# A change to a kernel

A Trainium2 kernel in raw Bass. Each change is traced through the code before it is run; then its result is given, and at the end why.

## The inputs

From the reference program:

~~~python
D_MODEL = 1024
BATCH = 1
SEQ = 512
DEPTH = 1
PLE_DIM = 256
ATTN_WIDTH = D_MODEL // 2
DIFF_HEADS = 4
DIFF_HEAD_DIM = ATTN_WIDTH // DIFF_HEADS // 2
CONV_WIDTH = D_MODEL // 2
CONV_KERNEL = 31
N_EXPERTS = 32
TOP_K = 4
EXPERT_FF = D_MODEL
SWIGLU_ALPHA = 1.702
SWIGLU_LIMIT = 7.0
Q_BLOCK = 128
MOE_BLOCK = 128
EPS = 1e-5
IN_COLS = 3 * ATTN_WIDTH + 2 * CONV_WIDTH + 2 * D_MODEL
kernel_name = "hybrid_diffattn_conformer_moe_ple"
_drawn_inputs = setup_inputs
def setup_inputs(seed: int = 0) -> dict:
    key = jax.random.key(seed)
    ks = iter(jax.random.split(key, 32))
    def nrm(shape, fan_in):
        return jax.random.normal(next(ks), shape, jnp.float32) * (fan_in ** -0.5)
    def gain(shape):
        return 1.0 + 0.02 * jax.random.normal(next(ks), shape, jnp.float32)
    def small(shape, s=0.02):
        return s * jax.random.normal(next(ks), shape, jnp.float32)
    L, D, E, F = DEPTH, D_MODEL, N_EXPERTS, EXPERT_FF
    return {
        "x": jax.random.normal(next(ks), (BATCH, SEQ, D), jnp.float32),
        "p": jax.random.normal(next(ks), (DEPTH, BATCH, SEQ, PLE_DIM), jnp.float32),
        "g_mix": gain((L, D)),
        "w_in": nrm((L, D, IN_COLS), D),
        "lambda_q1": small((L, DIFF_HEAD_DIM), 0.1),
        "lambda_k1": small((L, DIFF_HEAD_DIM), 0.1),
        "lambda_q2": small((L, DIFF_HEAD_DIM), 0.1),
        "lambda_k2": small((L, DIFF_HEAD_DIM), 0.1),
        "g_subln": gain((L, 2 * DIFF_HEAD_DIM)),
        "w_attn_out": nrm((L, ATTN_WIDTH, D), ATTN_WIDTH),
        "w_dw": nrm((L, CONV_KERNEL, CONV_WIDTH), CONV_KERNEL),
        "b_dw": small((L, CONV_WIDTH)),
        "g_conv_ln": gain((L, CONV_WIDTH)),
        "b_conv_ln": small((L, CONV_WIDTH)),
        "w_conv_out": nrm((L, CONV_WIDTH, D), CONV_WIDTH),
        "w_o": nrm((L, D, D), D),
        "g_ffn": gain((L, D)),
        "w_router": nrm((L, D, E), D),
        "b_router": small((L, E), 0.01),
        "w_gate_up": nrm((L, E, D, 2 * F), D),
        "b_gate_up": small((L, E, 2 * F)),
        "w_down": nrm((L, E, F, D), F),
        "b_down": small((L, E, D)),
        "w_ple": nrm((L, PLE_DIM, D), PLE_DIM),
        "g_ple": gain((L, D)),
        "w_ple_gate": nrm((L, D, D), D),
        "g_final": gain((D,)),
    }
def setup_inputs(seed=0):
    import zlib
    import numpy as np
    out = dict(_drawn_inputs(seed))
    spreads = {}
    factors = {'b_conv_ln': 3.356,
     'b_gate_up': 6.061,
     'b_down': 6.936,
     'g_ple': 131.88,
     'g_final': 22.187,
     'g_conv_ln': 2.7,
     'g_subln': 2.771}
    for name, (base, spread) in spreads.items():
        noise = np.random.default_rng([zlib.crc32(name.encode()), seed]).standard_normal(out[name].shape)
        drawn = base * np.exp(spread * noise) if base else spread * noise
        out[name] = __import__('jax').numpy.asarray(drawn.astype(out[name].dtype))
    for name, factor in factors.items():
        out[name] = (out[name] * factor).astype(out[name].dtype)
    return out
~~~

## The kernel

This version passes the check below. Parts that the changes do not touch are left out, as marked.

~~~python
from contextlib import ExitStack
# ... lines 2 to 7 stand in the diff
ACT = mybir.ActivationFunctionType
AX_X = mybir.AxisListType.X
P = 128
BANK = 512
EPS = 1e-5
NEG = -1e30
SLOTS = 6
BT = P
def trunk_layer(nc, x, p, g_mix, w_in, lambda_q1, lambda_k1, lambda_q2, lambda_k2, g_subln,
# ... lines 17 to 19 left out
    S, D = x.shape[1], x.shape[2]
    AW = w_attn_out.shape[1]
    CW = w_conv_out.shape[1]
    PLE = p.shape[3]
    E = w_router.shape[2]
    F = w_down.shape[2]
    TAPS = w_dw.shape[1]
    HD = g_subln.shape[1]
    H = AW // HD
    QD = HD // 2
    TOP = 4
    TB = S // P
    KD = D // P
    FT = F // P
    CT = CW // P
    PAD = TAPS - 1
    ZW = S + PAD + 2
    MAXB = S * TOP // BT + E
# ... lines 38 to 43 stand in the diff
    out_t = out.rearrange("a (t q) d -> q (a t) d", q=P)
    u_rows = nc.dram_tensor("u_rows", (S, D), F32, kind="Internal").ap()
    sum_rows = nc.dram_tensor("sum_rows", (S + BT, D), F32, kind="Internal").ap()
# ... lines 47 to 60 left out
    uses = [len([i for i in range(len(dense)) if i % SLOTS == s]) for s in range(SLOTS)]
    with ExitStack() as ctx:
        def sb(name, shape, dt=F32):
            return ctx.enter_context(nc.sbuf_tensor(name, shape, dt))
        def sem(name):
            return ctx.enter_context(nc.semaphore(name))
# ... lines 67 to 77 stand in the diff
        uT = UT[:, :].rearrange("p (k s) -> p k s", k=KD)
# ... lines 79 to 85 stand in the diff
        pple = R1[:, :].rearrange("p (t d) -> p t d", t=TB)
        v_sb = R2[:, 0:2048].rearrange("p (t n) -> p t n", t=TB)
        z = R2[:, 2048:2048 + CT * ZW].rearrange("p (t s) -> p t s", t=CT)
        C0 = 2048 + CT * ZW
        conv = R2[:, C0:C0 + 2048].rearrange("p (t s) -> p t s", t=CT)
        u_tok = R2[:, 0:4096].rearrange("p (t d) -> p t d", t=TB)
        ex = R4[:, 0:2048].rearrange("p (b c k) -> p b c k", b=2, c=2)
        a_T = R4[:, 2048:3072].rearrange("p (b s) -> p b s", b=2)
        sg = R4[:, 3072:5120].rearrange("p (t s) -> p t s", t=4)
        junk = R4[:, 0:D]
# ... lines 96 to 106 stand in the diff
            q0 += n
            return R2[:, q0 - n:q0]
        lg = rt(TB * E).rearrange("p (t e) -> p t e", t=TB)
# ... lines 110 to 115 left out
        oh_j = UT[:, 0:16 * BT].rearrange("p (t k j) -> p t k j", t=TB, k=TOP)
        oh_r = R2[:, 0:16 * 3 * MAXB].rearrange("p (t k a b) -> p t k a b", t=TB, k=TOP, a=3)
        ident = sb("ident", [P, P])
        ones = sb("ones", [P, P])
        before = sb("before", [P, P])
        cmask = sb("cmask", [P, P])
        iota = sb("iota", [P, BT])
        tokid = sb("tokid", [P, TB])
# ... lines 124 to 131 stand in the diff
        rs = sb("rs", [P, TB])
        rr = sb("rr", [P, TB])
        oss = sb("oss", [P, TB, H])
# ... lines 135 to 166 left out
        from_tab = sb("from_tab", [BT, MAXB], I32)
        to_tab = sb("to_tab", [BT, MAXB], I32)
        from_c = sb("from_c", [BT, 1], I32)
        to_c = sb("to_c", [BT, 1], I32)
        gate_c = sb("gate_c", [BT, 1])
# ... lines 172 to 176 left out
        ring_in = [sem(f"ring_in{s}") for s in range(SLOTS)]
# ... lines 178 to 188 left out
        setup_out = sem("setup_out")
# ... lines 190 to 239 left out
        ple_out = sem("ple_out")
        u_stored = sem("u_stored")
        sum_stored = sem("sum_stored")
# ... lines 243 to 250 stand in the diff
        sig_ready = sem("sig_ready")
# ... lines 252 to 258 stand in the diff
        h2_in = sem("h2_in")
        pg = sem("pg")
        pg_sig = sem("pg_sig")
# ... lines 262 to 268 stand in the diff
                      "ple": (ple_mm, 8)}
        block = ctx.enter_context(nc.Block())
        def slot_of(name):
# ... lines 272 to 278 left out
        GUC, DNC = 4, 2
# ... lines 280 to 286 left out
        def chunk_slot(c):
            return flat(ring[:, c, :], 8 if c < GUC else 4)
        @block.sync
        def _(sp):
            sp.dma_start(x_sb, x_t).then_inc(x_in, 16)
            for i, (name, src) in enumerate(dense):
                if i >= SLOTS:
                    sp.wait_ge(*multiplied[dense[i - SLOTS][0]])
                k = src.shape[1]
                n = k * src.shape[2]
                sp.dma_start(flat(slot_of(name)[:, 0:n], k), src).then_inc(ring_in[i % SLOTS], 16)
                if name == "wo1":
                    sp.wait_ge(branch, KD)
                    sp.dma_start(x_sb, x_t).then_inc(x_again, 16)
                if name == "ple":
                    sp.dma_start(p_sb, p_t).then_inc(p_in, 16)
            for c in range(SLOTS):
                lies = max(i for i in range(len(dense)) if i % SLOTS == c)
                sp.wait_ge(*multiplied[dense[lies][0]])
                sp.dma_start(chunk_slot(c), expert_chunk(0, c)).then_inc(ring_in[c], 16)
            sp.wait_ge(tables, 1)
            with sp.Fori(1, E) as e:
# ... lines 309 to 323 stand in the diff
                sp.dma_start(out_t[:, t, :], u_tok[:, t, :]).then_inc(out_stored, 16)
            sp.wait_ge(out_stored, 16 * TB)
        @block.gpsimd
        def _(pool):
            n = 0
            def link(ins):
                nonlocal n
                n += 1
                ins.then_inc(pool_step, 1)
                pool.wait_ge(pool_step, n)
# ... lines 334 to 355 left out
            nc.gpsimd.dma_start(sum_rows[S:S + BT, :], y_sb).then_inc(sum_stored, 16)
            pool.wait_ge(sum_stored, 16)
            pool.wait_ge(base_ready, 2 * TB)
            nc.gpsimd.dma_start(sum_rows[0:S, :].rearrange("(t q) d -> q t d", q=P), x_sb)\
                .then_inc(sum_stored, 16)
            pool.wait_ge(u_stored, 16)
            pool.wait_ge(tables, 1)
            total = pool.value_load(starti[0:1, E:E + 1], min_val=1, max_val=MAXB - 1)
            link(nc.gpsimd.tensor_copy(from_c[:, :], from_tab[:, 0:1]))
# ... lines 365 to 385 stand in the diff
                                             in_=y_sb, in_offset=None, compute_op=ALU.add)\
                    .then_inc(scattered, 16)
                pool.wait_ge(scattered, (b + 1) * 16)
                nc.gpsimd.sem_inc(y_free, 1)
            pool.wait_ge(gathered, (total + 1) * 16)
        @block.scalar
        def _(act):
            n = 0
            def link(ins):
                nonlocal n
                n += 1
                ins.then_inc(act_step, 1)
                act.wait_ge(act_step, n)
            def row(v):
                return v.rearrange("(a n) -> a n", a=1) if len(v.shape) == 1 else v
            def load(dst, src):
                act.dma_start(dst, src).then_inc(small_in, 16)
            act.dma_start(gB[0][:, :], g_mix.to_broadcast([P, D])).then_inc(gains_in[0], 16)
            act.dma_start(gB[1][:, :], g_ffn.to_broadcast([P, D])).then_inc(gains_in[1], 16)
            load(R1[0:TAPS, 0:512], w_dw.rearrange("l j c -> (l j) c"))
# ... lines 406 to 412 stand in the diff
            load(b_rt[:, :], b_router.to_broadcast([P, E]))
            load(w_rt[:, :, :], w_router.rearrange("l (k q) e -> q (l k) e", q=P))
            act.wait_ge(consts, 9)
# ... lines 416 to 418 left out
            nc.scalar.activation(rs[:, :], ss[:, :], ACT.Sqrt, bias=epsc[:, 0:1], scale=1.0 / D)\
                .then_inc(roots, 1)
            for t in range(TB):
                for h in range(2):
                    act.wait_ge(turned, 2 * t + h + 1)
                    nc.scalar.activation(uT[:, 4 * h:4 * h + 4, t * P:(t + 1) * P],
                                         ps[:, 4 + (2 * t + h) % 4, :].rearrange("p (k s) -> p k s", k=4),
                                         ACT.Copy).then_inc(turned_out, 1)
            act.wait_ge(zpad0, 1)
            for i in range(20):
# ... lines 429 to 431 left out
                if j == 0:
                    ins = nc.scalar.activation(z[:, t, PAD:PAD + S], src, ACT.Copy)
                elif j == 1:
# ... lines 435 to 441 stand in the diff
                    ins = nc.scalar.activation(kT[:, t, :], src, ACT.Copy)
                else:
                    ins = nc.scalar.activation(v_sb[:, t, :], src, ACT.Copy)
                ins.then_inc(proj_out, 1)
            nc.scalar.activation(lame[:, :], lam2[:, :], ACT.Exp).then_inc(lam_exp, 1)
            def exps(i):
# ... lines 448 to 451 left out
                for c in range(2):
                    nc.scalar.activation(ex[:, i % 2, c, 0:w], ps[:, 4 + 2 * (i % 2) + c, 0:w], ACT.Exp,
                                         bias=nmx[:, i % 2, c:c + 1],
                                         accum_out=den[:, i % 2, c:c + 1]).then_inc(exped, 1)
            def turned_a(i):
# ... lines 457 to 460 left out
                nc.scalar.activation(a_T[:, i % 2, 0:w], ps[:, i % 2, 0:w], ACT.Copy).then_inc(a_out, 1)
            def results(i):
                h, t = i // TB, i % TB
                act.wait_ge(pv, i + 1)
                nc.scalar.activation(o_tok[:, t, h * HD:(h + 1) * HD], ps[:, 2, (i % 4) * P:(i % 4 + 1) * P],
                                     ACT.Copy).then_inc(o_cp, 1)
# ... lines 467 to 478 left out
            act.wait_ge(conv_c, CT)
# ... lines 480 to 485 left out
            nc.scalar.activation(ors[:, :, :], oss[:, :, :], ACT.Sqrt, bias=epsc[:, 1:2],
                                 scale=1.0 / (HD * (1.0 - LAM_INIT) ** 2)).then_inc(o_root, 1)
            for t in range(CT):
                act.wait_ge(conv_n, t + 1)
                nc.scalar.activation(sg[:, t, :], conv[:, t, :], ACT.Sigmoid,
                                     bias=cvec[:, t, TAPS + 2:TAPS + 3],
                                     scale=cvec[:, t, TAPS + 1:TAPS + 2]).then_inc(conv_ready, 1)
            for h in range(H):
                act.wait_ge(o_turned, h + 1)
                nc.scalar.activation(o_T[:, h, :], ps[:, h, :], ACT.Copy).then_inc(o_out, 1)
# ... lines 496 to 503 left out
            act.wait_ge(m_ready, KD)
            for t in range(TB):
                act.wait_ge(h1_half, 2 * t + 2)
                link(nc.scalar.activation(junk, x_sb[:, t, :], ACT.Square, accum_out=ss[:, t:t + 1]))
                nc.scalar.activation(rs[:, t:t + 1], ss[:, t:t + 1], ACT.Sqrt, bias=epsc[:, 0:1],
                                     scale=1.0 / D).then_inc(roots, 1)
                for h in range(2):
                    act.wait_ge(turned, 8 + 2 * t + h + 1)
                    nc.scalar.activation(uT[:, 4 * h:4 * h + 4, t * P:(t + 1) * P],
                                         ps[:, 4 + (2 * t + h) % 4, :].rearrange("p (k s) -> p k s", k=4),
                                         ACT.Copy).then_inc(turned_out, 1)
            act.dma_start(gB[0][:, :], g_ple.to_broadcast([P, D])).then_inc(gains_in[0], 16)
# ... lines 516 to 521 stand in the diff
                act.wait_ge(ptr, k + 1)
                nc.scalar.activation(pT[:, k, :], ps[:, 2 + k, :], ACT.Copy).then_inc(pT_out, 1)
            for i in range(2 * TB):
                act.wait_ge(ple_mm, i + 1)
                nc.scalar.activation(pple[:, i // 2, (i % 2) * 512:(i % 2 + 1) * 512], ps[:, 4 + i % 2, :],
                                     ACT.Copy).then_inc(ple_out, 1)
# ... lines 528 to 550 stand in the diff
                link(nc.scalar.activation(junk, x_sb[:, t, :], ACT.Square, accum_out=ss[:, t:t + 1]))
            nc.scalar.activation(rs[:, :], ss[:, :], ACT.Sqrt, bias=epsc[:, 0:1], scale=1.0 / D)\
                .then_inc(roots, 1)
            for t in range(TB):
                for h in range(2):
                    act.wait_ge(turned, 16 + 2 * t + h + 1)
                    nc.scalar.activation(uT[:, 4 * h:4 * h + 4, t * P:(t + 1) * P],
                                         ps[:, 4 + (2 * t + h) % 4, :].rearrange("p (k s) -> p k s", k=4),
                                         ACT.Copy).then_inc(turned_out, 1)
            for i in range(2 * TB):
# ... lines 561 to 563 left out
                nc.scalar.activation(sg[:, i % 4, :], ps[:, i % 4, :], ACT.Sigmoid).then_inc(pg_sig, 1)
            for t in range(TB):
                act.wait_ge(h3_half, 2 * t + 2)
                link(nc.scalar.activation(junk, x_sb[:, t, :], ACT.Square, accum_out=ss[:, t:t + 1]))
                nc.scalar.activation(rs[:, t:t + 1], ss[:, t:t + 1], ACT.Sqrt, bias=epsc[:, 0:1],
                                     scale=1.0 / D).then_inc(roots, 1)
        @block.vector
        def _(dve):
            n = 0
            def link(ins):
                nonlocal n
                n += 1
                ins.then_inc(dve_step, 1)
                dve.wait_ge(dve_step, n)
            def norm(src, dst, g):
                for t in range(TB):
                    nc.vector.scalar_tensor_tensor(dst[:, t, :], src[:, t, :], rr[:, t:t + 1], g[:, :],
                                                   ALU.mult, ALU.mult).then_inc(normed, 1)
            dve.wait_ge(roots, 1)
            dve.wait_ge(gains_in[0], 16)
            link(nc.vector.reciprocal(rr[:, :], rs[:, :]))
            norm(x_sb, x_sb, gB[0])
# ... lines 586 to 593 stand in the diff
            for t in range(CT):
# ... lines 595 to 601 stand in the diff
                                        cvec[:, t, TAPS:TAPS + 1], ALU.mult, ALU.add).then_inc(conv_tap, 1)
            with dve.Fori(1, TAPS) as j:
                for t in range(CT):
                    dve.wait_ge(conv_tap, j * CT + (t + 1 - CT))
                    nc.vector.scalar_tensor_tensor(conv[:, t, :], z[:, t, bass.ds(j, S)],
                                                   cvec[:, t, bass.ds(j, 1)], conv[:, t, :],
                                                   ALU.mult, ALU.add).then_inc(conv_tap, 1)
            dve.wait_ge(conv_tap, TAPS * CT)
# ... lines 610 to 623 left out
            def mix(i):
# ... lines 625 to 630 left out
                nc.vector.scalar_tensor_tensor(ex[:, b, 0, 0:w], ex[:, b, 1, 0:w], nrl[:, b:b + 1],
                                               ex[:, b, 0, 0:w], ALU.mult, ALU.add).then_inc(mixed, 1)
# ... lines 633 to 646 left out
            for t in range(CT):
                nc.vector.tensor_tensor(conv[:, t, :], conv[:, t, :], ex[:, 0, 1, :], ALU.mult).then_inc(conv_n, 1)
# ... lines 649 to 655 left out
            for t in range(CT):
# ... lines 657 to 659 left out
                nc.vector.tensor_tensor(conv[:, t, :], conv[:, t, :], sg[:, t, :], ALU.mult).then_inc(conv_out, 1)
            for k in range(KD):
# ... lines 662 to 666 left out
                nc.vector.tensor_tensor(mT[:, k, :], mT[:, k, :], sg[:, k % 2, :], ALU.add).then_inc(m_ready, 1)
            dve.wait_ge(x_again, 16)
            dve.wait_ge(gains_in[1], 16)
            for t in range(TB):
                for h in range(2):
# ... lines 672 to 674 left out
                    nc.vector.tensor_tensor(xs, xs, ps[:, i % 4, :], ALU.add).then_inc(h1_half, 1)
                dve.wait_ge(roots, 1 + t + 1)
                link(nc.vector.reciprocal(rr[:, t:t + 1], rs[:, t:t + 1]))
                nc.vector.scalar_tensor_tensor(u_tok[:, t, :], x_sb[:, t, :], rr[:, t:t + 1], gB[1][:, :],
                                               ALU.mult, ALU.mult).then_inc(normed, 1)
# ... lines 680 to 732 left out
            link(nc.vector.tensor_tensor(oh_j.rearrange("p t k j -> p (t k) j"),
                                         iota[:, :].unsqueeze(1).to_broadcast([P, nj, BT]),
                                         slf[:, 0, :].unsqueeze(2).to_broadcast([P, nj, BT]), ALU.is_equal))
            link(nc.vector.tensor_tensor(oh_r[:, :, :, 2, :].rearrange("p t k b -> p (t k) b"),
                                         iota[:, 0:MAXB].unsqueeze(1).to_broadcast([P, nj, MAXB]),
                                         slf[:, 1, :].unsqueeze(2).to_broadcast([P, nj, MAXB]), ALU.is_equal))
            link(nc.vector.tensor_tensor(oh_r[:, :, :, 1, :].rearrange("p t k b -> p (t k) b"),
                                         oh_r[:, :, :, 2, :].rearrange("p t k b -> p (t k) b"),
                                         gate[:, :, :].rearrange("p t k -> p (t k)").unsqueeze(2)
                                         .to_broadcast([P, nj, MAXB]), ALU.mult))
# ... lines 743 to 748 stand in the diff
            link(nc.vector.tensor_copy(gate_tab[:, :], tab[:, 1, :]))
            link(nc.vector.tensor_scalar(inval, tab[:, 2, :], -1.0, 1.0, ALU.mult, ALU.add))
            link(nc.vector.scalar_tensor_tensor(tabf[:, 1, :], inval, spare[:, 0:1], tabf[:, 0, :],
                                                ALU.mult, ALU.add))
            link(nc.vector.tensor_copy(from_tab[:, :], tabf[:, 0, :]))
            nc.vector.tensor_copy(to_tab[:, :], tabf[:, 1, :]).then_inc(tables, 1)
            for i in range(2 * TB):
                dve.wait_ge(bdn, i + 1)
# ... lines 757 to 791 stand in the diff
            norm(x_sb, u_tok, gB[0])
            dve.wait_ge(gains_in[1], 32)
            for i in range(2 * TB):
# ... lines 795 to 797 left out
                link(nc.vector.tensor_tensor(sg[:, i % 4, :], sg[:, i % 4, :], pple[:, t, sl], ALU.mult))
                nc.vector.tensor_tensor(x_sb[:, t, sl], x_sb[:, t, sl], sg[:, i % 4, :], ALU.add)\
                    .then_inc(h3_half, 1)
            for t in range(TB):
# ... lines 802 to 804 left out
                nc.vector.scalar_tensor_tensor(u_tok[:, t, :], x_sb[:, t, :], rr[:, t:t + 1], gB[1][:, :],
                                               ALU.mult, ALU.mult).then_inc(out_ready, 1)
        @block.tensor
        def _(pe):
            def mm(o, a, b, start, stop, **kw):
                return nc.tensor.matmul(o, a, b, start=start, stop=stop, **kw)
            def arrived(name):
                i = at[name]
                pe.wait_ge(ring_in[i % SLOTS], 16 * (i // SLOTS + 1))
            def turn_rows(src, i):
                t, h = i // 2, i % 2
                for k in range(4):
                    last = nc.tensor.transpose(ps[:, 4 + i % 4, k * P:(k + 1) * P],
                                               src[:, t, (4 * h + k) * P:(4 * h + k + 1) * P], ident[:, :])
                last.then_inc(turned, 1)
            def weights(name, k):
                n = 8 if k == KD else k
                return flat(slot_of(name)[:, 0:n * (4096 // n)], n)
# ... lines 823 to 834 stand in the diff
                    pe.wait_ge(normed, i // 2 + 1)
                if i >= 4:
# ... lines 837 to 843 stand in the diff
                    arrived(name)
                if i >= 4:
                    pe.wait_ge(proj_out, i - 3)
                w = weights(name, KD)
                for k in range(KD):
                    cs = slice((i % 4) * P, (i % 4 + 1) * P)
                    if name == "v":
                        last = mm(ps[:, i % 4, :], uT[:, k, cs], w[:, k, :], k == 0, k == KD - 1)
# ... lines 852 to 883 left out
            for i in range(NI + 2):
                if i < NI:
                    score(i)
                if i == 2:
                    pe.wait_ge(conv_tap, TAPS * CT)
# ... lines 889 to 895 left out
            pe.wait_ge(conv_sq, CT)
# ... lines 897 to 919 left out
            for k in range(KD):
# ... lines 921 to 925 left out
                if k == 0:
                    pe.wait_ge(o_out, H)
                    pe.wait_ge(conv_out, CT)
# ... lines 929 to 951 left out
            pe.wait_ge(m_ready, KD)
# ... lines 953 to 1001 left out
            for i in range(2 * TB):
# ... lines 1003 to 1005 left out
                mm(ps[:, 2 + h, :], gdT[:, t * P:(t + 1) * P], b_dn[:, h * 512:(h + 1) * 512], True, True)\
# ... lines 1007 to 1010 left out
            def turn_x():
                for k in range(KD):
# ... lines 1013 to 1055 stand in the diff
                if i >= 4:
                    pe.wait_ge(turned_out, 16 + i - 3)
                turn_rows(u_tok, i)
            pe.wait_ge(turned_out, 24)
            for i in range(2 * TB):
                t, h = i // 2, i % 2
                if i < 2:
                    pe.wait_ge(ring_in[h], 16 * (uses[h] + E + 1))
# ... lines 1064 to 1087 left out
~~~

## The check

Each version is built for the chip and then run in the instruction-level simulator with its race detector on. The run must end, and the outputs must be finite and agree with the reference within bounds. A version can fail by a data race, a semaphore race, a deadlock, NaN or inf, wrong values, a read of memory that it has not written, or a refusal by the build. The simulator fills memory that was never written with NaN and refuses most reads of bytes that still belong to an earlier tile. The race detector takes semaphore waits and drains, with what follows from them, as order. Queue order serves between TensorE's matmuls and transposes, except in the row-tile case below; on another engine it does not order a compute instruction's write after an earlier compute instruction's read, whatever the distance. It also counts as data races, when nothing orders them, two engines on one PSUM bank and 32-partition quadrant, reads included; two matmuls from different row tiles of one tiling mode into one bank and quadrant; and two Pool instructions in which different Q7 cores both read or both write the same 16 partitions, the cores being counted from each operand's start partition. A wait on an engine's compute instruction covers its earlier compute instructions. Most reads of SBUF or PSUM bytes last written under another tensor's name are refused, padding included.

## Change 1, to the kernel above

~~~diff
--- before.py
+++ after.py
@@ -2,6 +2,7 @@
 import concourse.bass as bass
 from concourse import mybir
 F32 = mybir.dt.float32
+F32R = mybir.dt.float32r
 I32 = mybir.dt.int32
 U32 = mybir.dt.uint32
 ALU = mybir.AluOpType
@@ -38,6 +39,7 @@
     SCALE = float(QD) ** -0.5
     LAM_INIT = 0.2
     ALPHA, LIMIT = 1.702, 7.0
+    NB, KP = 4, 2
     assert (S, D, AW, CW, E, F, H) == (512, 1024, 512, 512, 32, 1024, 4) and TB == 4
     x_t = x.rearrange("a (t q) d -> q (a t) d", q=P)
     p_t = p.rearrange("l a (t q) d -> q (l a t) d", q=P)
@@ -67,11 +69,15 @@
         ps = ctx.enter_context(nc.psum_tensor("ps", [P, 8, BANK], F32))
         ring = sb("ring", [P, SLOTS, 4096])
         X = sb("X", [P, TB * D])
-        UT = sb("UT", [P, KD * S])
         R1 = sb("R1", [P, 4096])
-        R2 = sb("R2", [P, 2048 + CT * ZW + 2048])
-        R4 = sb("R4", [P, 5120])
         gB = [sb("gB0", [P, D]), sb("gB1", [P, D])]
+        RW = 2048 + CT * ZW + 2048
+        with ExitStack() as first_use:
+            UT, R2, R4 = (first_use.enter_context(nc.sbuf_tensor(name, [P, w], F32)) for name, w in
+                          (("UT", KD * S),
+                           ("R2", RW),
+                           ("R4", 5120)))
+        UTr, R2r, R4r = sb("UTr", [P, KD * S], F32R), sb("R2r", [P, RW], F32R), sb("R4r", [P, 5120], F32R)
         x_sb = X[:, :].rearrange("p (t d) -> p t d", t=TB)
         o_tok = X[:, 0:2048].rearrange("p (t d) -> p t d", t=TB)
         o_T = X[:, 2048:4096].rearrange("p (h s) -> p h s", h=H)
@@ -79,7 +85,6 @@
         qT = R1[:, 0:2048].rearrange("p (h s) -> p h s", h=H)
         kT = R1[:, 2048:4096].rearrange("p (h s) -> p h s", h=H)
         vecs = R1[0:TAPS + 3, 0:512]
-        bgu = R1[:, 512:1024].rearrange("p (a n) -> p a n", a=2)
         lamb = R1[:, 1024:1280].rearrange("p (a n) -> p a n", a=4)
         lprod = R1[:, 1280:1408].rearrange("p (a n) -> p a n", a=2)
         mT = R1[:, :].rearrange("p (k s) -> p k s", k=KD)
@@ -96,11 +101,15 @@
         xg = R4[0:BT, 0:1024]
         b_dn = R4[0:E, 0:1024]
         y_sb = R4[0:BT, 1024:2048]
-        xT = R4[:, 2048:3072].rearrange("p (k n) -> p k n", k=KD)
-        hT = R4[:, 3072:4096].rearrange("p (k n) -> p k n", k=FT)
-        gl_b = R4[:, 4096:5120].rearrange("p (b t g n) -> p b t g n", b=2, t=2, g=2)
-        gate_b, lin_b, sig_b, lg_b = (R2[:, 4096 + 512 * i:4608 + 512 * i].rearrange("p (b t n) -> p b t n", b=2, t=2)
-                                      for i in range(4))
+        x_hi = R4r[:, 2048:3072]
+        x_lo = R4r[:, 3072:4096]
+        hT = R4[:, 4096:5120].rearrange("p (k n) -> p k n", k=FT)
+        bgu = R4[0:2 * E, 3072:5120]
+        bgu_parts = R2r[0:2 * E, 4096:6144]
+        w_hi = R2r[:, 0:4096].rearrange("p (b k n) -> p b k n", b=NB, k=KP)
+        w_lo = UTr[:, 0:4096].rearrange("p (b k n) -> p b k n", b=NB, k=KP)
+        gate_b, lin_b, sig_b, lg_b, h_tok = (X[:, 512 * i:512 * (i + 1)].rearrange("p (b n) -> p b n", b=2)
+                                             for i in range(5))
         q0 = C0
         def rt(n):
             nonlocal q0
@@ -124,8 +133,12 @@
         spare = sb("spare", [BT, 1])
         gsub = sb("gsub", [P, HD])
         cvec = sb("cvec", [P, CT, TAPS + 3])
-        bias = sb("bias", [P, E, FT, 2])
-        bias_e = sb("bias_e", [P, FT, 2])
+        eye2 = sb("eye2", [2 * E, E])
+        own = sb("own", [2 * E, 2, E])
+        bounds = sb("bounds", [2 * E, 2])
+        sel2 = sb("sel2", [2 * E, 2, MAXB])
+        sel_tab = sb("sel_tab", [2 * E, MAXB])
+        sel_c = sb("sel_c", [2 * E, P], F32R)
         b_rt = sb("b_rt", [P, E])
         w_rt = sb("w_rt", [P, KD, E])
         ss = sb("ss", [P, TB])
@@ -243,8 +256,21 @@
         gathered = sem("gathered")
         scattered = sem("scattered")
         cols_ready = sem("cols_ready")
+        from_ready = sem("from_ready")
+        to_ready = sem("to_ready")
         x_turned = sem("x_turned")
-        xT_ready = sem("xT_ready")
+        x_hi_ready = sem("x_hi_ready")
+        hi_ready = sem("hi_ready")
+        lo_ready = sem("lo_ready")
+        piece_used = sem("piece_used")
+        bgu_in = sem("bgu_in")
+        bgu_hi = sem("bgu_hi")
+        bgu_split = sem("bgu_split")
+        sel_ready = sem("sel_ready")
+        x_split = sem("x_split")
+        down_in = sem("down_in")
+        h_turned = sem("h_turned")
+        hT_ready = sem("hT_ready")
         gu_done = sem("gu_done")
         gu_read = sem("gu_read")
         gate_ready = sem("gate_ready")
@@ -252,7 +278,6 @@
         h_ready = sem("h_ready")
         dve_block = sem("dve_block")
         down_done = sem("down_done")
-        y_read = sem("y_read")
         y_ready = sem("y_ready")
         y_free = sem("y_free")
         passed = {"pe": sem("pe_passed"), "pool": sem("pool_passed")}
@@ -262,7 +287,8 @@
         h3_half = sem("h3_half")
         out_ready = sem("out_ready")
         out_stored = sem("out_stored")
-        SMALL = 12 * 16
+        SMALL = 11 * 16
+        PC = KD // KP
         multiplied = {"conv_a": (proj, 4), "conv_g": (proj, 8), "q": (proj, 12), "k": (proj, 16), "v": (proj, 20),
                       "ga0": (gates, 4), "gb0": (gates, 4), "ga1": (gates, 8), "gb1": (gates, 8),
                       "ao": (branch, 8), "co": (branch, 8), "wo0": (wo_done, 7), "wo1": (wo_done, 8),
@@ -309,15 +335,15 @@
                 first = sp.value_load(starti[0:1, bass.ds(e, 1)], min_val=1, max_val=MAXB - 1)
                 for c in range(SLOTS):
                     if c < GUC:
-                        sp.wait_ge(gu_done, first * GUC + (c + 1))
+                        sp.wait_ge(lo_ready, first * (GUC * PC) + (c + 1) * PC)
                     else:
                         sp.wait_ge(down_done, first * DNC + (c + 1 - GUC))
                     sp.dma_start(chunk_slot(c), expert_chunk(e, c)).then_inc(ring_in[c], 16)
             total = sp.value_load(starti[0:1, E:E + 1], min_val=1, max_val=MAXB - 1)
             for c in range(2):
-                sp.wait_ge(gu_done, total * GUC + (c + 1))
+                sp.wait_ge(lo_ready, total * (GUC * PC) + (c + 1) * PC)
                 sp.dma_start(flat(ring[:, c, :], KD), cols(w_pg_v, c)).then_inc(ring_in[c], 16)
-            sp.wait_ge(y_free, total + 1)
+            sp.wait_ge(y_free, total + 2)
             sp.dma_start(x_sb, sum_rows[0:S, :].rearrange("(t q) d -> q t d", q=P)).then_inc(h2_in, 16)
             for t in range(TB):
                 sp.wait_ge(out_ready, t + 1)
@@ -365,21 +391,27 @@
             nc.gpsimd.indirect_dma_start(out=xg, out_offset=None, in_=u_rows[:, :],
                                          in_offset=bass.IndirectOffsetOnAxis(ap=from_c[:, 0:1], axis=0))\
                 .then_inc(gathered, 16)
+            nc.gpsimd.memset(gate_c[:, :], 0.0).then_inc(cols_ready, 1)
+            nc.gpsimd.tensor_copy(sel_c[:, :], sel_tab[:, 0:1].to_broadcast([2 * E, P])).then_inc(sel_ready, 1)
             pool.wait_ge(sum_stored, 32)
-            nc.gpsimd.sem_inc(y_free, 1)
+            nc.gpsimd.sem_inc(y_free, 2)
             with pool.Fori(0, total) as b:
                 pool.wait_ge(gathered, (b + 1) * 16)
                 pool.wait_ge(x_turned, b + 1)
-                nc.gpsimd.tensor_copy(from_c[:, :], from_tab[:, bass.ds(b + 1, 1)]).then_inc(cols_ready, 1)
-                pool.wait_ge(cols_ready, b * 3 + 1)
+                nc.gpsimd.tensor_copy(from_c[:, :], from_tab[:, bass.ds(b + 1, 1)]).then_inc(from_ready, 1)
+                pool.wait_ge(from_ready, b + 1)
                 nc.gpsimd.sem_inc(passed["pool"], 1)
                 nc.gpsimd.indirect_dma_start(out=xg, out_offset=None, in_=u_rows[:, :],
                                              in_offset=bass.IndirectOffsetOnAxis(ap=from_c[:, 0:1], axis=0))\
                     .then_inc(gathered, 16)
-                nc.gpsimd.tensor_copy(to_c[:, :], to_tab[:, bass.ds(b, 1)]).then_inc(cols_ready, 1)
+                pool.wait_ge(y_ready, b * 2 + 2)
                 nc.gpsimd.tensor_copy(gate_c[:, :], gate_tab[:, bass.ds(b, 1)]).then_inc(cols_ready, 1)
-                pool.wait_ge(cols_ready, b * 3 + 3)
-                pool.wait_ge(y_ready, (b + 1) * 2)
+                nc.gpsimd.tensor_copy(to_c[:, :], to_tab[:, bass.ds(b, 1)]).then_inc(to_ready, 1)
+                pool.wait_ge(gu_done, b * GUC + GUC)
+                nc.gpsimd.tensor_copy(sel_c[:, :], sel_tab[:, bass.ds(b + 1, 1)].to_broadcast([2 * E, P]))\
+                    .then_inc(sel_ready, 1)
+                pool.wait_ge(to_ready, b + 1)
+                pool.wait_ge(y_ready, b * 2 + 4)
                 nc.gpsimd.sem_inc(passed["pool"], 1)
                 nc.gpsimd.indirect_dma_start(out=sum_rows[:, :],
                                              out_offset=bass.IndirectOffsetOnAxis(ap=to_c[:, 0:1], axis=0),
@@ -406,7 +438,6 @@
             load(R1[TAPS:TAPS + 1, 0:512], b_dw)
             load(R1[TAPS + 1:TAPS + 2, 0:512], g_conv_ln)
             load(R1[TAPS + 2:TAPS + 3, 0:512], b_conv_ln)
-            load(bgu, b_gate_up.rearrange("l e (i n) -> (l e i) n", i=FT).rearrange("(a r) n -> r a n", a=2))
             for j, v in enumerate((lambda_q1, lambda_k1, lambda_q2, lambda_k2)):
                 load(lamb[:, j, :], v.to_broadcast([P, QD]))
             load(gsub[:, :], g_subln.to_broadcast([P, HD]))
@@ -435,7 +466,7 @@
                     ins = nc.scalar.activation(sg[:, t, :], src, ACT.Sigmoid)
                 elif j == 2:
                     if t == 0:
-                        act.wait_ge(setup_out, 2)
+                        act.wait_ge(setup_out, 1)
                         act.wait_ge(lam_dot, 1)
                     ins = nc.scalar.activation(qT[:, t, :], src, ACT.Copy, scale=SCALE)
                 elif j == 3:
@@ -516,6 +547,9 @@
             act.wait_ge(normed, 2 * TB)
             act.dma_start(gB[1][:, :], row(g_final).to_broadcast([P, D])).then_inc(gains_in[1], 16)
             act.dma_start(b_dn, b_down.rearrange("l e d -> (l e) d")).then_inc(bdn_in, 16)
+            for a in range(2):
+                act.dma_start(bgu[a * E:(a + 1) * E, :], b_gate_up.rearrange("l e n -> (l e) n"))\
+                    .then_inc(bgu_in, 16)
             act.wait_ge(top_ready, 1)
             nc.scalar.activation(ge[:, :, :], gd[:, :, :], ACT.Exp).then_inc(gexp, 1)
             for k in range(PLE // P):
@@ -528,23 +562,55 @@
             act.wait_ge(gd_turned, 1)
             nc.scalar.activation(gdT, ps[0:E, 6, :], ACT.Copy).then_inc(gdT_out, 1)
             act.wait_ge(tables, 1)
-            total = act.value_load(starti[0:1, E:E + 1], min_val=1, max_val=MAXB - 1)
-            with act.Fori(0, total) as b:
-                act.wait_ge(x_turned, b + 1)
-                nc.scalar.activation(xT, ps[:, 4:6, :].rearrange("p a (k n) -> p (a k) n", n=BT), ACT.Copy)\
-                    .then_inc(xT_ready, 1)
-                for c in range(GUC):
-                    act.wait_ge(gate_ready, b * GUC + c + 1)
-                    nc.scalar.activation(sig_b[:, c % 2], gate_b[:, c % 2], ACT.Sigmoid, scale=ALPHA)\
-                        .then_inc(sig_ready, 1)
-                act.wait_ge(cols_ready, b * 3 + 3)
+            act.wait_ge(bgu_in, 32)
+            nc.scalar.activation(bgu_parts, bgu, ACT.Copy).then_inc(bgu_hi, 1)
+            def results_out(b, more=0):
+                act.wait_ge(cols_ready, b + 1)
                 act.wait_ge(y_free, b + 1)
-                act.wait_ge(down_done, b * DNC + 2 * DNC)
+                act.wait_ge(down_done, b * DNC + DNC)
                 for h in range(2):
                     nc.scalar.activation(y_sb[:, h * 512:(h + 1) * 512], ps[0:BT, 6 + h, :], ACT.Copy,
                                          scale=gate_c[:, 0:1]).then_inc(y_ready, 1)
-                act.wait_ge(y_ready, b * 2 + 2)
-                nc.scalar.sem_inc(y_read, 2)
+            with act.Fori(0, E) as e:
+                first = act.value_load(starti[0:1, bass.ds(e, 1)], min_val=0, max_val=MAXB - 1)
+                end = act.value_load(starti[0:1, bass.ds(e + 1, 1)], min_val=1, max_val=MAXB - 1)
+                with act.Fori(first, end) as b:
+                    def hi(p):
+                        c = p // PC
+                        if p % PC == 0:
+                            act.wait_ge(ring_in[c], (e + (uses[c] + 1)) * 16)
+                        act.wait_ge(piece_used, b * (GUC * PC) + (p + 1))
+                        nc.scalar.activation(w_hi[:, p % NB], chunk_slot(c)[:, p % PC * KP:(p % PC + 1) * KP, :],
+                                             ACT.Copy).then_inc(hi_ready, 1)
+                    def hT_out(c):
+                        act.wait_ge(h_turned, b * GUC + (c + 3))
+                        nc.scalar.activation(hT[:, 2 * c:2 * c + 2, :],
+                                             ps[:, 2 + c % 2, 0:2 * BT].rearrange("p (k n) -> p k n", k=2),
+                                             ACT.Copy).then_inc(hT_ready, 1)
+                    act.wait_ge(x_turned, b + 1)
+                    nc.scalar.activation(x_hi, ps[:, 4:6, :].rearrange("p a n -> p (a n)"), ACT.Copy)\
+                        .then_inc(x_hi_ready, 1)
+                    for p in range(PC):
+                        hi(p)
+                    results_out(b)
+                    for c in range(GUC):
+                        if c < GUC - 1:
+                            for p in range(PC * (c + 1), PC * (c + 2)):
+                                hi(p)
+                                if c >= 1 and p % PC == 1:
+                                    hT_out(c - 1)
+                        else:
+                            hT_out(c - 1)
+                            act.wait_ge(ring_in[GUC], (e + (uses[GUC] + 1)) * 16)
+                            nc.scalar.sem_inc(down_in, 1)
+                        act.wait_ge(gate_ready, b * GUC + c + 1)
+                        nc.scalar.activation(sig_b[:, c % 2], gate_b[:, c % 2], ACT.Sigmoid, scale=ALPHA)\
+                            .then_inc(sig_ready, 1)
+                    hT_out(GUC - 1)
+                    act.wait_ge(ring_in[GUC + 1], (e + (uses[GUC + 1] + 1)) * 16)
+                    nc.scalar.sem_inc(down_in, 1)
+            total = act.value_load(starti[0:1, E:E + 1], min_val=1, max_val=MAXB - 1)
+            results_out(total)
             act.wait_ge(h2_in, 16)
             act.wait_ge(x_turned, total + 1)
             for t in range(TB):
@@ -586,8 +652,7 @@
             dve.wait_ge(setup_tr, 1)
             nc.vector.tensor_copy(cvec[:, :, :], ps[:, 0, 0:CT * (TAPS + 3)].rearrange("p (t j) -> p t j", t=CT))\
                 .then_inc(setup_out, 1)
-            nc.vector.tensor_copy(bias[:, :, :, :].rearrange("p (a e) i g -> p a g (e i)", a=2),
-                                  ps[:, 1, :].rearrange("p (a g r) -> p a g r", a=2, g=2)).then_inc(setup_out, 1)
+            link(nc.vector.tensor_tensor(eye2[:, :], ident[0:2 * E, 0:E], ident[0:2 * E, E:2 * E], ALU.add))
             dve.wait_ge(small_in, SMALL)
             link(nc.vector.tensor_tensor(lprod, lamb[:, 0:4:2, :], lamb[:, 1:4:2, :], ALU.mult))
             nc.vector.tensor_reduce(lam2[:, :], lprod, AX_X, ALU.add).then_inc(lam_dot, 1)
@@ -595,7 +660,7 @@
                 dve.wait_ge(proj_out, CT + t + 1)
                 nc.vector.tensor_tensor(z[:, t, PAD:PAD + S], z[:, t, PAD:PAD + S], sg[:, t, :], ALU.mult)\
                     .then_inc(z_ready, 1)
-            dve.wait_ge(setup_out, 2)
+            dve.wait_ge(setup_out, 1)
             for t in range(CT):
                 dve.wait_ge(z_ready, t + 1)
                 nc.vector.tensor_scalar(conv[:, t, :], z[:, t, 0:S], cvec[:, t, 0:1],
@@ -743,6 +808,13 @@
             for t in range(TB):
                 nc.vector.tensor_scalar(oh_r[:, t, :, 0, :], oh_r[:, t, :, 2, :], tokid[:, t:t + 1], None, ALU.mult)\
                     .then_inc(onehots, 1)
+            link(nc.vector.tensor_tensor(own[:, 0, :], startf[0:2 * E, 0:E], eye2[:, :], ALU.mult))
+            link(nc.vector.tensor_tensor(own[:, 1, :], startf[0:2 * E, 1:E + 1], eye2[:, :], ALU.mult))
+            link(nc.vector.tensor_reduce(bounds[:, :], own[:, :, :], AX_X, ALU.add))
+            for a in range(2):
+                link(nc.vector.tensor_scalar(sel2[:, a, :], iota[0:2 * E, 0:MAXB], bounds[:, a:a + 1], None,
+                                             ALU.is_ge))
+            link(nc.vector.tensor_tensor(sel_tab[:, :], sel2[:, 0, :], sel2[:, 1, :], ALU.subtract))
             dve.wait_ge(table, 1)
             tab = ps[0:BT, 7, 0:3 * MAXB].rearrange("p (a b) -> p a b", a=3)
             link(nc.vector.tensor_copy(tabf[:, 0, :], tab[:, 0, :]))
@@ -757,35 +829,46 @@
                 xs = x_sb[:, i // 2, (i % 2) * 512:(i % 2 + 1) * 512]
                 nc.vector.tensor_tensor(xs, xs, ps[:, 2 + i % 2, :], ALU.add).then_inc(base_ready, 1)
             dve.wait_ge(tables, 1)
-            nc.vector.sem_inc(gu_read, GUC)
-            with dve.Fori(0, E) as e:
-                first = dve.value_load(starti[0:1, bass.ds(e, 1)], min_val=0, max_val=MAXB - 1)
-                last = dve.value_load(starti[0:1, bass.ds(e + 1, 1)], min_val=1, max_val=MAXB - 1)
-                nc.vector.tensor_copy(bias_e[:, :, :], bias[:, bass.ds(e, 1), :, :]
-                                      .rearrange("p a i g -> p (a i) g")).then_inc(setup_out, 1)
-                with dve.Fori(first, last) as b:
-                    for c in range(GUC):
-                        o = c % 2
-                        dve.wait_ge(gu_done, b * GUC + (c + 1 + GUC))
-                        if c == 0:
-                            dve.wait_ge(setup_out, e + 3)
-                        g4 = ps[:, c, 0:4 * BT].rearrange("p (t g n) -> p t g n", t=2, g=2)
-                        nc.vector.tensor_tensor(gl_b[:, o], g4,
-                                                bias_e[:, 2 * c:2 * c + 2, :].unsqueeze(3)
-                                                .to_broadcast([P, 2, 2, BT]), ALU.add).then_inc(gu_read, 1)
-                        dve.wait_ge(gu_read, b * GUC + (c + 1 + GUC))
-                        nc.vector.tensor_scalar(gate_b[:, o], gl_b[:, o, :, 0, :], LIMIT, None, ALU.min)\
-                            .then_inc(gate_ready, 1)
-                        nc.vector.tensor_scalar(lin_b[:, o], gl_b[:, o, :, 1, :], LIMIT, -LIMIT, ALU.min, ALU.max)\
-                            .then_inc(dve_block, 1)
-                        dve.wait_ge(gate_ready, b * GUC + c + 1)
-                        dve.wait_ge(dve_block, b * (2 * GUC) + 2 * c + 1)
-                        nc.vector.scalar_tensor_tensor(lg_b[:, o], lin_b[:, o], 1.0, gate_b[:, o],
-                                                       ALU.add, ALU.mult).then_inc(dve_block, 1)
-                        dve.wait_ge(dve_block, b * (2 * GUC) + 2 * c + 2)
-                        dve.wait_ge(sig_ready, b * GUC + c + 1)
-                        nc.vector.tensor_tensor(hT[:, 2 * c:2 * c + 2, :], lg_b[:, o], sig_b[:, o], ALU.mult)\
-                            .then_inc(h_ready, 1)
+            nc.vector.sem_inc(gu_read, 2)
+            nc.vector.sem_inc(lo_ready, GUC * PC)
+            dve.wait_ge(bgu_hi, 1)
+            nc.vector.tensor_tensor(bgu_parts[E:2 * E, :], bgu[E:2 * E, :], bgu_parts[E:2 * E, :].bitcast(F32),
+                                    ALU.subtract).then_inc(bgu_split, 1)
+            total = dve.value_load(starti[0:1, E:E + 1], min_val=1, max_val=MAXB - 1)
+            with dve.Fori(0, total) as b:
+                def lo(p):
+                    c = p // PC
+                    dve.wait_ge(hi_ready, b * (GUC * PC) + (p + 1))
+                    nc.vector.tensor_tensor(w_lo[:, p % NB], chunk_slot(c)[:, p % PC * KP:(p % PC + 1) * KP, :],
+                                            w_hi[:, p % NB].bitcast(F32), ALU.subtract).then_inc(lo_ready, 1)
+                lo(0)
+                dve.wait_ge(x_hi_ready, b + 1)
+                dve.wait_ge(bgu_split, 1)
+                nc.vector.tensor_tensor(x_lo, ps[:, 4:6, :].rearrange("p a n -> p (a n)"), x_hi.bitcast(F32),
+                                        ALU.subtract).then_inc(x_split, 1)
+                for p in range(1, PC):
+                    lo(p)
+                dve.wait_ge(sum_stored, 32)
+                for c in range(GUC):
+                    o = c % 2
+                    if c < GUC - 1:
+                        for p in range(PC * (c + 1), PC * (c + 2)):
+                            lo(p)
+                    dve.wait_ge(gu_done, b * GUC + (c + 1))
+                    g2 = ps[0:BT, c % 2, :].rearrange("p (n g) -> p g n", g=2)
+                    nc.vector.tensor_scalar(gate_b[:, o], g2[:, 0, :], LIMIT, None, ALU.min)\
+                        .then_inc(gate_ready, 1)
+                    nc.vector.tensor_scalar(lin_b[:, o], g2[:, 1, :], LIMIT, -LIMIT, ALU.min, ALU.max)\
+                        .then_inc(gu_read, 1)
+                    dve.wait_ge(gate_ready, b * GUC + c + 1)
+                    dve.wait_ge(gu_read, b * GUC + (c + 3))
+                    nc.vector.scalar_tensor_tensor(lg_b[:, o], lin_b[:, o], 1.0, gate_b[:, o],
+                                                   ALU.add, ALU.mult).then_inc(dve_block, 1)
+                    dve.wait_ge(dve_block, b * GUC + (c + 1))
+                    dve.wait_ge(sig_ready, b * GUC + (c + 1))
+                    dve.wait_ge(h_turned, b * GUC + (c + 1))
+                    nc.vector.tensor_tensor(h_tok[:, o], lg_b[:, o], sig_b[:, o], ALU.mult)\
+                        .then_inc(h_ready, 1)
             dve.wait_ge(roots, 1 + TB + 1)
             dve.wait_ge(gains_in[0], 32)
             link(nc.vector.reciprocal(rr[:, :], rs[:, :]))
@@ -823,12 +906,8 @@
             pe.wait_ge(consts, 9)
             pe.wait_ge(small_in, SMALL)
             for t in range(CT):
-                nc.tensor.transpose(ps[:, 0, t * (TAPS + 3):(t + 1) * (TAPS + 3)],
-                                    vecs[:, t * P:(t + 1) * P], ident[0:TAPS + 3, 0:TAPS + 3])
-            for a in range(2):
-                for g in range(2):
-                    last = nc.tensor.transpose(ps[:, 1, (2 * a + g) * P:(2 * a + g + 1) * P],
-                                               bgu[:, a, g:2 * P:2], ident[:, :])
+                last = nc.tensor.transpose(ps[:, 0, t * (TAPS + 3):(t + 1) * (TAPS + 3)],
+                                           vecs[:, t * P:(t + 1) * P], ident[0:TAPS + 3, 0:TAPS + 3])
             last.then_inc(setup_tr, 1)
             for i in range(2 * TB):
                 if i % 2 == 0:
@@ -837,7 +916,7 @@
                     pe.wait_ge(turned_out, i - 3)
                 turn_rows(x_sb, i)
             pe.wait_ge(turned_out, 8)
-            pe.wait_ge(setup_out, 2)
+            pe.wait_ge(setup_out, 1)
             for i in range(20):
                 name = ("conv_a", "conv_g", "q", "k", "v")[i // 4]
                 if i % 4 == 0:
@@ -1013,43 +1092,65 @@
                     last = nc.tensor.transpose(ps[:, 4 + k // 4, (k % 4) * BT:(k % 4 + 1) * BT],
                                                xg[:, k * P:(k + 1) * P], ident[:, :])
                 last.then_inc(x_turned, 1)
-            nc.tensor.sem_inc(y_read, 2)
-            nc.tensor.sem_inc(gu_done, GUC)
+            nc.tensor.sem_inc(piece_used, NB)
+            nc.tensor.sem_inc(h_turned, 2)
+            nc.tensor.sem_inc(hT_ready, 2)
             nc.tensor.sem_inc(down_done, DNC)
             pe.wait_ge(gathered, 16)
             turn_x()
-            with pe.Fori(0, E) as e:
-                first = pe.value_load(starti[0:1, bass.ds(e, 1)], min_val=0, max_val=MAXB - 1)
-                end = pe.value_load(starti[0:1, bass.ds(e + 1, 1)], min_val=1, max_val=MAXB - 1)
-                with pe.Fori(first, end) as b:
-                    pe.wait_ge(xT_ready, b + 1)
-                    for c in range(GUC):
-                        pe.wait_ge(ring_in[c], (e + (uses[c] + 1)) * 16)
-                        pe.wait_ge(gu_read, b * GUC + (c + 1))
-                        w = chunk_slot(c)
-                        for tg in range(4):
-                            t, g = tg // 2, tg % 2
-                            for j in range(KD):
-                                last = mm(ps[:, c, tg * BT:(tg + 1) * BT],
-                                          w[:, j, t * 2 * P + g:(t + 1) * 2 * P:2], xT[:, j, :],
-                                          j == 0, j == KD - 1)
-                        last.then_inc(gu_done, 1)
-                    for c in range(2):
-                        pe.wait_ge(ring_in[GUC + c], (e + (uses[GUC + c] + 1)) * 16)
-                        w = chunk_slot(GUC + c)
-                        for j in range(4):
-                            i = 4 * c + j
-                            if i % 2 == 0:
-                                pe.wait_ge(h_ready, b * GUC + (i // 2 + 1))
-                            for k in range(2):
-                                if i == 0 and k == 0:
-                                    pe.wait_ge(y_read, b * 2 + 2)
-                                last = mm(ps[:, 6 + k, :], hT[:, i, :], w[:, j, k * BANK:(k + 1) * BANK],
-                                          i == 0, i == FT - 1)
+            pe.wait_ge(bgu_split, 1)
+            x_hi3 = x_hi.rearrange("p (k n) -> p k n", k=KD)
+            x_lo3 = x_lo.rearrange("p (k n) -> p k n", k=KD)
+            total = pe.value_load(starti[0:1, E:E + 1], min_val=1, max_val=MAXB - 1)
+            with pe.Fori(0, total) as b:
+                def turn_h(c):
+                    pe.wait_ge(h_ready, b * GUC + (c + 1))
+                    pe.wait_ge(hT_ready, b * GUC + (c + 1))
+                    nc.tensor.sem_inc(passed["pe"], 1)
+                    for k in range(2):
+                        last = nc.tensor.transpose(ps[:, 2 + c % 2, k * BT:(k + 1) * BT],
+                                                   h_tok[:, c % 2, k * P:(k + 1) * P], ident[:, :])
+                    last.then_inc(h_turned, 1)
+                for c in range(GUC):
+                    o = ps[:, c % 2, :]
+                    for p in range(PC * c, PC * (c + 1)):
+                        pe.wait_ge(lo_ready, b * (GUC * PC) + (p + 1 + GUC * PC))
+                        if p == 0:
+                            pe.wait_ge(x_split, b + 1)
+                        if p % PC == 0:
+                            pe.wait_ge(gu_read, b * GUC + (c + 1))
+                        for j in range(KP):
+                            k = p % PC * KP + j
+                            mm(o, x_hi3[:, k, :], w_hi[:, p % NB, j, :], k == 0, False)
+                            mm(o, x_lo3[:, k, :], w_hi[:, p % NB, j, :], False, False)
+                            last = mm(o, x_hi3[:, k, :], w_lo[:, p % NB, j, :], False, False)
+                        last.then_inc(piece_used, 1)
+                    if c == 0:
+                        pe.wait_ge(sel_ready, b + 1)
+                    mm(o, sel_c[:, :], bgu_parts[:, c * 512:(c + 1) * 512], False, True).then_inc(gu_done, 1)
+                    if c >= 1:
+                        turn_h(c - 1)
+                def down(i):
+                    c = i // 4
+                    if i % 4 == 0:
+                        pe.wait_ge(down_in, b * DNC + (c + 1))
+                    if i % 2 == 0:
+                        pe.wait_ge(hT_ready, b * GUC + (i // 2 + 3))
+                    if i == 0:
+                        pe.wait_ge(y_ready, b * 2 + 2)
+                    w = chunk_slot(GUC + c)
+                    for k in range(2):
+                        last = mm(ps[:, 6 + k, :], hT[:, i, :], w[:, i % 4, k * BANK:(k + 1) * BANK],
+                                  i == 0, i == FT - 1)
+                    if i % 4 == 3:
                         last.then_inc(down_done, 1)
-                    pe.wait_ge(gathered, (b + 2) * 16)
-                    nc.tensor.sem_inc(passed["pe"], 1)
-                    turn_x()
+                for i in range(FT):
+                    down(i)
+                    if i == 1:
+                        turn_h(GUC - 1)
+                        pe.wait_ge(gathered, (b + 2) * 16)
+                        nc.tensor.sem_inc(passed["pe"], 1)
+                        turn_x()
             for i in range(2 * TB):
                 if i % 2 == 0:
                     pe.wait_ge(normed, 2 * TB + i // 2 + 1)
~~~

### Trace

1. Hunks in diff order.
 - F32R is added, with NB=4 and KP=2.
 - UT, R2 and R4 now live in an inner ExitStack that closes at once. UTr, R2r and R4r (F32R) are allocated after it, at the same sizes.
 - bgu moves from R1 to R4[0:64, 3072:5120]. x_hi and x_lo sit in R4r 2048:4096, hT in R4 4096:5120, bgu_parts in R2r 4096:6144, w_hi in R2r 0:4096, w_lo in UTr, and gate/lin/sig/lg/h_tok in X 0:2560.
 - bias is replaced by eye2, own, bounds, sel2, sel_tab and sel_c.
 - Semaphores are added, y_read is removed, SMALL becomes 11*16, and PC=4.
 - SP waits on lo_ready and y_free total+2. Pool adds memset, sel_c, from_ready and to_ready.
 - ACT splits the high parts, DVE the low parts, PE runs three products plus a bias matmul and turns h.

2. Space. Are UTr, R2r, R4r on the bytes of UT, R2, R4? Closing the inner stack frees three tensors of 4096, RW and 5120 words, and the next three have the same sizes in the same order. ZW = 512+30+2 = 544, so RW = 2048+2176+2048 = 6272. Removed: bias 32*8*2*4 = 2048 B and bias_e 64 B. Added: eye2 128, own 256, bounds 8, sel2 2*96*4 = 768 (MAXB = 2048/128+32 = 48, so 384), sel_tab 192, sel_c 512. The total falls.

3. Names. The check refuses most reads of bytes last written under another tensor's name. x_hi, x_lo: written as R4r, read as R4r. w_hi, w_lo, bgu_parts: written by ACT and DVE under R2r/UTr and read by PE and DVE under those. hT is R4: written by ACT, read by PE under R4. bgu: DMA under R4, read under R4. After the loop, uT is written under UT by ACT before PE reads it; u_tok under R2 is written by norm before reads. sg is R4[:,3072:5120], written by Sigmoid before DVE multiplies. Each pair agrees.

4. bgu against xg, b_dn, y_sb: R4 columns 0:2048 against 3072:5120, disjoint. sg in R4 3072:5120 was last used by the DVE m loop; the bgu DMA follows act.wait_ge(normed, 2*TB), and DVE's normed comes after m_ready on DVE. The wait on an engine's compute instruction covers its earlier compute instructions. pT placement is partly left out.

5. bgu_parts at R2r 4096:6144 overlies conv and rt scratch (C0 = 4224 on: lg, tab scratch) and oh_r. oh_r spans 16*3*48 = 2304 words, R2 0:2304. ACT writes bgu_parts after wait tables, which DVE raises last, so DVE scratch use is over. inval and tabf are read by DVE before that. gd, ge and gdense may lie in rt: the PE transpose of gdense ends at gd_turned, which ACT waited for. gdT, if in rt, would be read by PE in the bdn matmuls after tables on ACT; its location is left out. The old gate_b, lin_b and lg_b tiles lay in R2 4096:6144 and were written by DVE after its bdn loop, so that code gives ACT no such order. Is gdT in R2 4096:6144? The declaration is among lines 110 to 115 or 135 to 166 and cannot be settled. The rt helper returns views of P partitions; gdT is used bare as `gdT`, a view rather than a tensor, and so is b_dn. The deciding line is left out.

6. w_hi at R2r 0:4096 is written by ACT after tables. u_tok, in R2 0:4096, was turned by PE and stored by u_stored before oh_r, which DVE wrote there before. PE's table matmul reads oh_r; DVE waits table before raising tables. Ordered. UTr, written by DVE after its wait on table, holds oh_j and uT; PE reads of uT (router) precede onehots on PE or oh_j's write. Ordered.

7. X as scratch: x_sb holds h1 plus base until Pool stores it. DVE has `dve.wait_ge(sum_stored, 32)` before the first gate_b write. lo and x_lo do not touch X. ACT's sig_b write follows gate_ready. sum_stored goes 16 then, after a wait, 32. At the end SP loads x_sb after y_free total+2: Pool sets 2, then adds one per block, reaching total+2 after the last scatter. That scatter follows y_ready, ACT, down_done, PE's reads of hT, and so h_tok and all DVE writes. ACT's writes of sig_b and reads of gate_b precede too.

8. ps banks. Gate/up use banks 0 and 1, h turns banks 2 and 3, x turns 4 and 5, down 6 and 7. Is the base_ready read of banks 2, 3 on DVE over before PE's turn_h(0)? turn_h waits h_ready, which is after DVE's bdn loop. Banks 0, 1: router or prefix work is read by DVE before tables; PE waits lo_ready 17 then gu_read. Bank 7 holds the table, read before tables. Banks 4, 5 at turn_x: pple reads by ACT; the unchanged turn_x wrote the same banks after waits in left-out lines.

9. Matmul by dtype. x_hi3 and w_hi are F32R, sel_c F32R [64,128], bgu_parts F32R 64 rows. ACT, DVE and Pool write F32R outputs, so rounding happens at the writer. x_lo takes PSUM in0 and one SBUF input: one PSUM tensor only. Pool's sel_c copy reads and writes SBUF. bgu_parts[E:2E] starts at partition 32 and all three operands start there: same quadrant. eye2 is ident[0:64,0:32]+ident[0:64,32:64], both from partition 0.

10. Is the split complete? x_hi*w_hi + x_lo*w_hi + x_hi*w_lo, with the missing lo*lo small. The bias: rows 0:32 are hi, rows 32:64 bgu - hi; sel_c selects both rows e and 32+e. sel_tab = (b >= start_e) - (b >= end_e). The matmul sel_c.T @ bgu_parts gives the bias on every token. The columns are interleaved gate/lin; g2 rearranges "(n g)". Chunk c has 512 columns = 256 pairs, so h_tok [128,256] and hT tiles 2c, 2c+1. Ring chunk c is viewed as 8 k by 512. Right.

11. ACT counters. hi(p) waits piece_used b*16+p+1; PE preincrements 4. p=0, b=0: 1 <= 4. p=4: needs 5, one real piece. For p=0, b=1: 17 needs 13 pieces of block 0, so slot 0 (piece 12) is free. Right. DVE's reading of w_hi slot p is ordered before reuse because PE's piece waits lo_ready. w_lo slot: DVE lo(p) waits hi_ready p+1, which implies piece_used. lo_ready offset 16: PE wants b*16+p+17. SP wants first*16+(c+1)*4 for expert e: the previous block first-1 ends at 16+(first-1)*16+(c+1)*4, equal. lo done implies hi done for that chunk.

12. Do sem increments on sequencers order things? `nc.vector.sem_inc(lo_ready, 16)` comes before all lo. The counts only grow, and each later value needs the real increments. SP's wait at first>=1 is over 16. `nc.gpsimd.sem_inc(y_free, 2)` starts ACT's results_out(0) at 1 and (1) at 2; b=2 needs 3, i.e. block 0 scattered.

13. results_out(b) at block b emits block b-1's result. b=0: cols_ready 1 (memset of gate_c to 0), down_done 2 (preset), and it reads ps banks 6, 7 before any down matmul. Bank 7 0:144 held the table, and gd_turned wrote bank 6 in part; o_T copies read ps[:, h], and wo uses low banks. Are banks 6, 7 fully written? turn_rows uses 4 + i%4, 512 columns each, so banks 6 and 7 are fully written and finite. Scaled by zero gives zeros into y_sb. y_sb's earlier use: the zero store of Pool awaits sum_stored 16; y_free follows 32. 14. Pool in block b waits y_ready 2b+2 (ACT's results_out(b) has read gate_c), then writes gate b, raising cols_ready to b+2; results_out(b+1) wants b+2. sel_c is rewritten only after gu_done 4b+4, the last bias matmul. The scatter waits y_ready 2b+4, given by results_out(b+1) inside the next trip, or by results_out(total) after the loop. That needs y_free b+2, and 2+b is already present. The column b+1 <= 47 lies inside sel_tab's 48.

15. Cycles between ACT, DVE and PE at middle trips. ACT c=1: hi(8) needs piece 4 used; after hi(9) hT_out(0) needs h_turned 3, i.e. turn_h(0) behind chunk 1's matmuls. Those need lo(4..7), done in DVE's c=0, and h_ready 1, whose sig(0) ended ACT's c=0. c=2 repeats it. At c=3 hT_out(2) needs turn_h(2) behind chunk 3, with sig(2) already given. Then sig(3), hT_out(3): turn_h(3) stands after down(1), which needs down_in 2b+1 and hT_ready 4b+3. ACT gave both. turn_x then needs the gather, which Pool issues after x_turned. No ring of waits.

16. Reuse on DVE itself. lg_b at c+2 overwrites what the h_tok instruction of c read: the wait on gate_ready of c+2 covers it. lin_b and gate_b: dve_block of c was waited for. x_lo over bgu: bgu_split is waited for. hT over bgu's columns: h_turned follows h_ready, later on DVE. x_hi and x_lo of the next block follow x_turned, behind the PE matmuls that read them. Chunks 4, 5 reach PE through ACT's wait and down_in.

17. Setup counts: loads are 4 vectors, 4 lambdas, gsub, b_rt, w_rt = 11, matching SMALL. setup_out has one increment and every wait says 1. No printed wait on y_read or xT_ready remains.

18. The PE side of the bias: K=64 joins a K=128 group in one bank, as the group's last matmul with start False, so no bits are cleared between. Per the Trainium skill's PSUM page only the first matmul of a group clears has_written. Both row tiles begin at row 0, and the detector's clause names different row tiles of one tiling mode.

19. Weighing. No printed line leads to a failure. The riskiest new access is ACT's write of bgu_parts at tables over routing scratch: DVE's last reads there are closed by `.then_inc(tables, 1)`, but where gdT and pT lie is not printed, and a data race there is the chief residual risk. The forecast is a pass.

Verdict before the run: it passes the check (chance of passing: 70 in 100).

### Result

The version passed the check.

## Why change 1 passed

A near version deadlocked:

~~~text
DeadlockException: Deadlock detected!
simulate(): machine quiescent with 6 timeline(s) still parked — deadlock:
  Core 0: ACT waits for PL, PL waits for ACT.
  The program has branches, so an instruction said to be still to come may never run.
  Core 0: ACT is stuck at I-3104 (FusedRegOps, just before kernel.py:572): y_free (Sem203) is 1 and must be >= 2. PL I-294 (EventSemaphore, just after kernel.py:416) would add 1, but comes 3 instructions after I-289, where PL is stuck.
[cut]
~~~

From that version to this one:

~~~diff
--- before.py
+++ after.py
@@ -344,5 +344,5 @@
                 sp.wait_ge(lo_ready, total * (GUC * PC) + (c + 1) * PC)
                 sp.dma_start(flat(ring[:, c, :], KD), cols(w_pg_v, c)).then_inc(ring_in[c], 16)
-            sp.wait_ge(y_free, total + 1)
+            sp.wait_ge(y_free, total + 2)
             sp.dma_start(x_sb, sum_rows[0:S, :].rearrange("(t q) d -> q t d", q=P)).then_inc(h2_in, 16)
             for t in range(TB):
@@ -395,5 +395,5 @@
             nc.gpsimd.tensor_copy(sel_c[:, :], sel_tab[:, 0:1].to_broadcast([2 * E, P])).then_inc(sel_ready, 1)
             pool.wait_ge(sum_stored, 32)
-            nc.gpsimd.sem_inc(y_free, 1)
+            nc.gpsimd.sem_inc(y_free, 2)
             with pool.Fori(0, total) as b:
                 pool.wait_ge(gathered, (b + 1) * 16)
~~~

The place most easily broken is the one-block delay of results. `results_out(b)` runs inside trip b but copies out block b-1, so block b reaches `y_sb` only in `results_out(b+1)`. Before it adds one to `y_free`, Pool in block b waits for `y_ready` at `b * 2 + 4`, which includes that call's two copies. That call itself waits for `y_free` at b+2.

With a preset of 2, b completed scatters give exactly b+2, so ACT may write block b's result once block b-1 is scattered. The first call only writes `y_sb` scaled by the zeroed `gate_c`; nothing scatters it.

The near version presets 1. `results_out(0)` passes, then `results_out(1)` needs 2, as printed: `y_free (Sem203) is 1 and must be >= 2`. Pool's addition comes three instructions after its stuck I-289, likely the `y_ready` wait for 4, which only that call can satisfy.

SP's wait moves with the preset: 2 plus total scatters is `total + 2`. Leaving `total + 1` beside a preset of 2 would let the reload start before the last scatter is counted (not run). The rule comes from the code's counts and the message: a wait must be reachable by increments that do not depend on the waiter having passed it.

The trace in hindsight. Steps 12 and 14 decided it. Step 12 took the preset of 2 through the first calls, and step 14 set `results_out(b+1)` against "2+b is already present", which is exactly the count the near version lacks.

Step 2 wrote "2*96*4 = 768" for `sel2`; the value is 2*48*4 = 384, which the same sentence then gives. Step 5 says that `bgu_parts`, at columns 4096 to 6144 of R2r, overlies `oh_r`; it does not, since `oh_r` lies at R2 0:2304, as that step's next sentence says, and it is `w_hi` that covers it.

Steps 4, 5 and 6, and step 13's account of earlier bank use, rested partly on left-out lines. The pass settles step 5's doubt about `gdT` as the checker sees it, along with the mix of K=64 and K=128 matmuls in step 18. It says nothing about the chip.

To carry over. When a result is copied out one block later than it is made, recount the buffer-free semaphore for the first two trips: the preset must cover the extra first call, and the final wait must rise by the same amount.
